# A change to a kernel

A Trainium2 kernel in Tile. Each change is traced through the code before it is run; then its result is given, and at the end why.

## The inputs

From the reference program:

~~~python
D_MODEL = 1024
BATCH = 1
SEQ = 256
DEPTH = 2
N_MIXERS = 2
N_SSM_LAYERS = (DEPTH + 1) // 2
N_ATTN_LAYERS = DEPTH // 2
SSM_WIDTH = D_MODEL
SSM_GROUP = 16
SSM_GROUPS = SSM_WIDTH // SSM_GROUP
SSM_STATE = 64
DT_MIN = 1e-3
DT_MAX = 1e-1
HEAD_DIM = 128
N_HEADS = D_MODEL // HEAD_DIM
ATTN_WIDTH = N_HEADS * HEAD_DIM
ROT_DIM = HEAD_DIM // 4
ROPE_THETA = 500000.0
MOBA_BLOCK = 256
MOBA_TOPK = 3
Q_CHUNK = 128
NORM_EPS = 1e-6
CHUNK = 64
SUB_CHUNK = 16
POOL_WIDTH = 512
POOL_GROUPS = 4
POOL_WINDOWS = (2, 4, 8, 16)
POOL_GROUP_DIM = POOL_WIDTH // POOL_GROUPS
HGRN_HEADS = 4
HGRN_EXPAND = 128
HGRN_HEAD_DIM = 128
HGRN_FORGET = HGRN_HEADS * HGRN_EXPAND
HGRN_INPUT = HGRN_HEADS * HGRN_HEAD_DIM
N_BRANCHES = 2
D_IN = POOL_WIDTH + 2 * HGRN_FORGET + 2 * HGRN_INPUT + N_BRANCHES * D_MODEL
D_FF = 2816
EPS = 1e-6
_drawn_inputs = setup_inputs
def setup_inputs(seed=0):
    out = dict(first_inputs(seed))
    for name, value in second_inputs(seed + 1).items():
        if name != "x":
            out[name + "_2"] = value
    return out
def setup_inputs(seed=0):
    import zlib
    import numpy as np
    out = dict(_drawn_inputs(seed))
    spreads = {}
    factors = {'norm_g': 5.89,
     'ssm_a_re': 8.0,
     'ssm_b_re': 3.524,
     'ssm_b_im': 3.595,
     'ssm_c_re': 3.57,
     'ssm_c_im': 3.528,
     'ssm_b_glu': 8.0,
     'attn_q_gain': 8.0,
     'attn_k_gain': 8.0,
     'lb_logits_2': 183.042,
     'hgrn_norm_2': 192.795,
     'ffn1_norm_2': 8.0,
     'ffn1_w_gate_2': 3.776,
     'ffn1_w_up_2': 3.54,
     'ffn1_w_down_2': 3.532,
     'mix_norm_2': 32.544,
     'pool_scale_2': 64.0,
     'ffn2_norm_2': 8.0,
     'ffn2_w_gate_2': 3.787,
     'ffn2_w_up_2': 3.546,
     'ffn2_w_down_2': 3.543}
    for name, (base, spread) in spreads.items():
        noise = np.random.default_rng([zlib.crc32(name.encode()), seed]).standard_normal(out[name].shape)
        drawn = base * np.exp(spread * noise) if base else spread * noise
        out[name] = __import__('jax').numpy.asarray(drawn.astype(out[name].dtype))
    for name, factor in factors.items():
        out[name] = (out[name] * factor).astype(out[name].dtype)
    return out
~~~

## The kernel

This version passes the check below. Parts that the changes do not touch are left out, as marked.

~~~python
from contextlib import ExitStack
from itertools import islice, zip_longest
import numpy as np
import concourse.bass as bass
import concourse.tile as tile
from concourse import mybir
F32 = mybir.dt.float32
F32R = mybir.dt.float32r
I32 = mybir.dt.int32
U8 = mybir.dt.uint8
AF = mybir.ActivationFunctionType
ALU = mybir.AluOpType
AX = mybir.AxisListType
PSUM = bass.MemoryType.PSUM
P = 128
T = 256
D = 1024
KC = D // P
EPS = 1e-6
NEG = -3.0e38
# ... lines 21 to 26 stand in the diff
        self.nc = tc.nc
        self.const = ctx.enter_context(tc.tile_pool(name="const", bufs=1))
        self.wp = ctx.enter_context(tc.tile_pool(name="wp", bufs=4))
        self.ap = ctx.enter_context(tc.tile_pool(name="ap", bufs=1))
        self.ps = ctx.enter_context(tc.tile_pool(name="ps", bufs=4, space=PSUM))
        self.n = 0
    def name(self, s):
        self.n += 1
        return f"{s}_{self.n}"
    def c(self, shape, name, dtype=F32):
        return self.const.tile(shape, dtype, tag=name, name=name)
    def e(self, shape, name, dtype=F32):
        return self.ap.tile(shape, dtype, tag="e", name=self.name(name), bufs=8)
    def f(self, shape, name, dtype=F32):
        return self.ap.tile(shape, dtype, tag="f", name=self.name(name), bufs=3)
    def t(self, shape, name, dtype=F32):
        return self.ap.tile(shape, dtype, tag="t", name=self.name(name), bufs=6)
    def big(self, shape, name, dtype=F32):
        return self.ap.tile(shape, dtype, tag="big", name=self.name(name), bufs=1)
    def s(self, shape, name, bufs=4):
        return self.ap.tile(shape, F32, tag="s", name=self.name(name), bufs=8)
    def psum(self, tag, shape, name):
        return self.ps.tile(shape, F32, tag=tag, name=self.name(name), bufs=4)
    def raw(self, src, kc, cols):
        raw = self.wp.tile([P, kc, cols], F32, tag="raw", name=self.name("raw"), bufs=3)
        self.nc.sync.dma_start(raw, src.rearrange("(c p) n -> p c n", p=P))
        return raw
    def high(self, raw, kc, cols):
        hi = self.wp.tile([P, kc, cols], F32R, tag="whi", name=self.name("whi"))
        self.nc.scalar.copy(hi, raw)
        return hi
    def low(self, raw, hi, kc, cols):
        lo = self.wp.tile([P, kc, cols], F32R, tag="wlo", name=self.name("wlo"))
# ... lines 60 to 94 stand in the diff
                    self.ready += 1
                yield
# ... lines 97 to 105 stand in the diff
                return self.flush()
            if self.ready > self.taken + 2 - self.held:
                return
            next(self.conv)
    def flush(self):
        while self.lows:
            self.lower()
    def take(self):
        i = self.taken
        while self.ready <= i:
            next(self.conv)
        while self.done <= i:
            self.lower()
        self.taken += 1
        return self.parts[i]
    def slot(self, mm, tasks=(), pe=(), conv=4):
        tasks = list(tasks)
        if conv > 2 and self.ready < self.taken + 2:
            conv += 2
        n = max(len(tasks), 1)
        done = 0
        for i in range(n):
            if i < len(tasks):
                tasks[i]()
            k = conv * (i + 1) // n
            self.convert(k - done)
            done = k
        if conv < 4:
            self.flush()
        pe = sorted(pe, key=lambda x: x[0])
        at = 0
        for _ in mm:
            while pe and pe[0][0] <= at:
                pe.pop(0)[1]()
            at += 1
        for _, f in pe:
            f()
    def products(self, acc, w, x, ks):
        for m in range(2):
            for k in ks:
                sl = slice(m * P, (m + 1) * P)
                self.mm3(acc[:, m], [y[:, k, sl] for y in w], [y[:, k] for y in x], k == 0 and m == 0, k == KC - 1 and m == 1)
                yield
    def rows_of(self, acc, x, w, k0, n, first, last):
        for t in range(2):
            for k in range(n):
                sl = slice(t * P, (t + 1) * P)
                self.mm3(acc[t], [y[:, k0 + k, sl] for y in x], [y[:, k] for y in w], first and k == 0, last and k == n - 1)
                yield
    def mm3(self, out, a, b, start, stop):
        nc = self.nc
        (ah, al), (bh, bl) = a, b
        nc.tensor.matmul(out, ah, bh, start=start, stop=False)
        nc.tensor.matmul(out, ah, bl, start=False, stop=False)
        nc.tensor.matmul(out, al, bh, start=False, stop=stop)
    def pair(self, tag="ps", name="p"):
        return [self.psum(tag, [P, 512], name) for _ in range(2)]
    def gemm_part(self, acc, w, x, ks):
        for _ in self.products(acc, w, x, ks):
            pass
    def split(self, hi, lo, x):
        self.nc.scalar.copy(hi, x)
        self.nc.vector.tensor_tensor(lo, x, hi.bitcast(F32), op=ALU.subtract)
    def split_scaled(self, hi, lo, x, g):
        nc = self.nc
        nc.scalar.activation(hi, x, AF.Copy, scale=g)
        nc.vector.scalar_tensor_tensor(lo, x, g, hi.bitcast(F32), op0=ALU.mult, op1=ALU.subtract)
    def rsqrt(self, x, n):
        y = self.s([P, n], "rs")
        for _ in self.newton(x, y, n):
            pass
        return y
    def newton(self, x, y, n):
        nc = self.nc
        a = self.s([P, n], "ra")
        nc.vector.tensor_scalar(y.bitcast(I32), x.bitcast(I32), -0.5, 1597463007.0, op0=ALU.mult, op1=ALU.add)
        yield
        for _ in range(3):
            nc.vector.tensor_tensor(a, x, y, op=ALU.mult)
            yield
            nc.vector.scalar_tensor_tensor(a, a, -0.5, y, op0=ALU.mult, op1=ALU.mult)
            yield
            nc.vector.scalar_tensor_tensor(y, a, 1.5, y, op0=ALU.add, op1=ALU.mult)
            yield
    def between(self, steps, every):
        for i, _ in enumerate(steps):
            if i % every == every - 1:
                self.convert(1)
    def rows(self, col, blocks):
        ps = self.psum("acc", [P, blocks * P], "row")
        for b in range(blocks):
            self.nc.tensor.matmul(ps[:, b * P:(b + 1) * P], col[:, b:b + 1].broadcast_to([P, P]), self.ident,
                                  start=True, stop=True)
        return ps
def bc2(r):
    return r[:, None, :].broadcast_to([P, 2, T])
class Norm:
    def __init__(self, K, h, g, tag):
        self.K, self.h, self.g, self.tag = K, h, g, tag
        self.tp = {}
        self.ss = K.s([P, 2, 2], "ss")
        self.x = None
    def half(self, hf, t):
        return self.h[:, t, hf * 512:(hf + 1) * 512]
    def leave(self, hf, t, acc):
        hs = self.half(hf, t)
        self.K.nc.vector.tensor_tensor(hs, acc, hs, op=ALU.add)
    def square(self, hf, t):
        K = self.K
        K.nc.scalar.activation(K.t([P, 512], "sq"), self.half(hf, t), AF.Square, accum_out=self.ss[:, t, hf:hf + 1])
    def turn(self, hf, t):
        K = self.K
        for c in range(4):
            if t == 0 and c % 2 == 0:
                self.tp[hf, c // 2] = K.psum(self.tag, [P, 2, 2, P], "tp")
            k = 4 * hf + c
            K.nc.tensor.transpose(self.tp[hf, c // 2][:, c % 2, t], self.h[:, t, k * P:(k + 1) * P], K.ident)
    def parts(self, hf):
        K = self.K
        if self.x is None:
            self.x = [K.e([P, KC, T], n, F32R) for n in ("xghi", "xglo")]
        for i in range(2):
            p = self.tp[hf, i].rearrange("p c t q -> p c (t q)")
            ks = [4 * hf + 2 * i + c for c in range(2)]
            gs = [self.g[:, k:k + 1] for k in ks]
            for c, k in enumerate(ks):
                K.nc.scalar.activation(self.x[0][:, k], p[:, c], AF.Copy, scale=gs[c])
            for c, k in enumerate(ks):
                K.nc.vector.scalar_tensor_tensor(self.x[1][:, k], p[:, c], gs[c], self.x[0][:, k].bitcast(F32),
                                                 op0=ALU.mult, op1=ALU.subtract)
    def done(self, t):
        pass
    def begin(self, per):
        def second():
            self.turn(1, 1)
            self.parts(1)
            for t in range(2):
                self.square(1, t)
        return [(per - 1, lambda: self.turn(1, 0)), (3 * per - 1, second)]
    def col_(self):
        K = self.K
        x = K.s([P, 2], "ms")
        K.nc.vector.tensor_tensor(x, self.ss[:, :, 0], self.ss[:, :, 1], op=ALU.add)
        K.nc.vector.tensor_scalar(x, x, 1.0 / D, EPS, op0=ALU.mult, op1=ALU.add)
        self.col = K.rsqrt(x, 2)
    def half_col(self):
        K = self.K
        self.col05 = K.s([P, 2], "col05")
        K.nc.vector.tensor_scalar(self.col05, self.col, 0.5, None, op0=ALU.mult)
    def rows(self):
        self.ps = self.K.rows(self.col, 2)
    def row_(self):
        K = self.K
        self.R = K.ap.tile([P, T], F32, tag="rstd", name=K.name("rstd"), bufs=2)
        K.nc.vector.tensor_copy(self.R, self.ps)
def row_units(w, c, n=KC):
    return [(4, 512, [(0, w[k * P:(k + 4) * P, c:c + 512])]) for k in range(0, n, 4)]
def out_units(w):
    return row_units(w, 0) + row_units(w, 512)
def out_project(K, get, x, nxt, tasks=(), pe=()):
    for hf in range(2):
        acc = K.pair()
        for kh in range(2):
            if hf and not kh:
                def turned():
                    nxt.turn(0, 1)
                    nxt.parts(0)
                    for t in range(2):
                        nxt.square(0, t)
                pe = [(3, lambda: nxt.turn(0, 0)), (4, turned)]
            K.slot(K.rows_of(acc, x, get(), 4 * kh, 4, kh == 0, kh == 1), tasks, pe)
# ... lines 277 to 307 stand in the diff
        parts[j] = hh[:, 0], hh[:, 1]
    def down(j, w, hf, t):
        for k in range(2):
            c0 = hf * 512
            K.mm3(acc[hf][t], [a[:, k, t * P:(t + 1) * P] for a in parts[j]], [a[:, k, c0:c0 + 512] for a in w],
                  j == 0 and k == 0, j == n - 1 and k == 1)
            yield
# ... lines 315 to 343 stand in the diff
        divide(j)
    K.slot(downs(j - 1, w[0], ((0, 0), (0, 1), (1, 0))), [lambda: gated(j, 0), lambda: gated(j, 1)],
           [(2, lambda: turn(j, 0)), (4, turned)])
    K.held = 1
    w.append(K.take())
    K.slot(downs(j, w[1], ((0, 0), (0, 1))))
    for t in range(2):
        nxt.leave(0, t, acc[0][t])
    def rest():
        yield from down(j - 1, w[0], 1, 1)
        yield from down(j, w[1], 1, 0)
        nxt.leave(1, 0, acc[1][0])
        nxt.parts(0)
        for t in range(2):
            nxt.square(0, t)
        nxt.done(0)
        yield from down(j, w[1], 1, 1)
    K.slot(rest(), [], [(1, lambda: nxt.turn(0, 0)), (2, lambda: nxt.turn(0, 1))], conv=0)
    K.held = 0
    nxt.leave(1, 1, acc[1][1])
    nxt.done(1)
G = 64
NS = 64
CH = 16
L = 4
J = T // L
NPR = G // 2
def ssm(K, x, g, gcol, w_in, a_re, a_im, log_dt, b_re, b_im, c_re, c_im, d_skip, w_glu, rest0, rest1, rest2, w_out, follow):
    nc = K.nc
    V = nc.vector
    ws = []
    def load():
        s = len(ws)
        ws.append(K.raw(w_in[:, s * 256:(s + 1) * 256], KC, 256))
    h = K.h
    prm = K.t([NPR, 3, P], "prm")
    ldt = K.s([NPR, 2], "ldt")
    nc.scalar.dma_start(ldt, log_dt.rearrange("(q g) -> q g", g=2))
# ... lines 382 to 384 left out
    g16 = K.t([2 * KC, P], "norm_g_rows")
    nc.scalar.dma_start(g16, g.rearrange("l (m p) -> (l m) p", p=P))
    nc.sync.dma_start(h[:, 1], x[P:T])
    w0 = K.wp.tile([P, KC, 256], F32, tag="raw", name=K.name("raw"), bufs=3)
    for k in range(0, KC, 4):
        nc.sync.dma_start(w0[:, k:k + 4], w_in[k * P:(k + 4) * P, 0:256].rearrange("(c p) n -> p c n", p=P))
    ws.append(w0)
    raw = K.e([P, 2, 2, NPR, CH], "bc")
    for i, b in enumerate((b_re, b_im)):
        nc.sync.dma_start(raw[:, 0, i], b.rearrange("(q g) p c -> (g p) q c", g=2))
    load()
    cin = K.e([P, 2, KC, 2, NS], "cin")
    for i, c in enumerate((c_re, c_im)):
        nc.sync.dma_start(cin[:, i, :, 0], c.rearrange("(m g) c p -> (g c) m p", m=KC))
    load()
    dsk = K.s([P, KC], "dsk")
# ... lines 401 to 403 left out
    bx = [K.e([P, 2, L, 8, 2 * CH], "bx") for _ in range(4)]
    bps = [K.wp.tile([P, 2, 2, NPR, CH], F32, tag="wlo", name=K.name("bp")) for _ in range(2)]
    bp = [bps[t // 2][:, t % 2] for t in range(L - 1)] + [raw[:, 0]]
    S = K.big([P, 2, NPR, J + 1], "S")
# ... lines 408 to 413 left out
    pt, pd = K.psum("acc", [P, 2, NPR], "pt"), K.psum("ps", [P, NPR], "pd")
    nc.tensor.transpose(pd, prm[:, 2], K.ident[:NPR, :NPR])
    for i in range(2):
        nc.tensor.transpose(pt[:, i], prm[:, i], K.ident[:NPR, :NPR])
# ... lines 418 to 420 left out
    nc.scalar.copy(warm, K.ones)
    xg = K.e([P, KC, T], "xg")
    xps = [K.psum("acc" if 0 < k < 3 else "ps", [P, 2, 2, P], "xp") for k in range(4)]
    for t in range(2):
        for k in range(KC):
            nc.tensor.transpose(xps[k // 2][:, k % 2, t], h[:, t, k * P:(k + 1) * P], K.ident)
        if t == 0:
            gp = K.psum("acc", [P, 2 * KC], "gp")
            nc.tensor.transpose(gp, g16, K.ident[:2 * KC, :2 * KC])
            nc.scalar.copy(gcol.rearrange("p l m -> p (l m)"), gp)
    xps = [x.rearrange("p i t c -> p i (t c)") for x in xps]
    for k in range(KC):
        nc.scalar.activation(xg[:, k], xps[k // 2][:, k % 2], AF.Copy, scale=gcol[:, 0, k:k + 1])
    ss = K.s([P, 2], "ss")
    for t in range(2):
        nc.scalar.activation(K.f([P, D], "sq"), h[:, t], AF.Square, accum_out=ss[:, t:t + 1])
    us = {}
    def proj(s):
        us[s] = K.psum("ps", [P, 2, T], "g")
        for m in range(2):
            for k in range(KC):
                nc.tensor.matmul(us[s][:, m], ws[s][:, k, m * P:(m + 1) * P], xg[:, k], start=k == 0, stop=k == KC - 1)
                yield
    def run(gen, n=None):
        for _ in islice(gen, n):
            pass
    def weave(gen, fill, n=1):
        for _ in gen:
# ... lines 449 to 457 left out
    t0, t1, t2, t3, t4, t5, mag, em, th, r, sn, cm = (new() for _ in range(12))
    ar, ai, fr, nfi, nr, den, nai1 = (new() for _ in range(7))
# ... lines 460 to 464 left out
        V.tensor_tensor(out, a, b, op=op)
    def ts(out, a, s1, s2, op0=ALU.mult, op1=ALU.add):
        V.tensor_scalar(out, a, s1, s2, op0=op0, op1=op1)
    def stt(out, a, s, b, op0=ALU.mult, op1=ALU.add):
        V.scalar_tensor_tensor(out, a, s, b, op0=op0, op1=op1)
# ... lines 470 to 487 left out
    def trig():
# ... lines 489 to 498 left out
        V.tensor_scalar(r, r, 0.5, None, op0=ALU.mult)
# ... lines 500 to 503 left out
        for _ in zip_longest(horner(t4, t3, [(-1.0) ** i / fact[2 * i + 1] for i in range(1, 7)]),
# ... lines 505 to 516 left out
    def powers():
# ... lines 518 to 522 left out
        for _ in zip_longest(magnitude(), trig()):
            pass
# ... lines 525 to 529 left out
    def factors():
# ... lines 531 to 540 left out
        tt(t0, t3, t0, ALU.subtract)
# ... lines 542 to 544 left out
    def squarings():
        wr, wi = ar, ai
        for i in range(4):
# ... lines 548 to 551 left out
            tt(pw[:, 0], t0, t1, ALU.subtract)
# ... lines 553 to 556 left out
    def norm():
        ms, y, a = (K.s([P, 2], x) for x in ("ms", "rs", "ra"))
        V.tensor_scalar(ms, ss, 1.0 / D, EPS, op0=ALU.mult, op1=ALU.add)
# ... lines 560 to 562 left out
        for _ in range(3):
# ... lines 564 to 569 left out
        stat.append(y)
    powers()
    def turn_c(i, m0):
        ct = K.psum("acc", [P, 4, P], "ct")
        for m in range(4):
            nc.tensor.transpose(ct[:, m], cin[:, i, m0 + m], K.ident)
        def evac():
            for gg in range(2):
                s = slice(gg * NS, (gg + 1) * NS)
                nc.scalar.mul(raw[s, 1, i, 4 * m0:4 * m0 + 16],
                              ct[s].rearrange("p m (q g c) -> p (m q) g c", g=2, c=CH)[:, :, gg], 1.0 - 2.0 * i)
        return evac
    def cmul(out, v, zr, zi):
        m1, m2 = (K.f([P, 2, NPR, CH], "m1") for _ in range(2))
        br, bi = (c[:, None, :, None].broadcast_to([P, 2, NPR, CH]) for c in (zr, zi))
        V.tensor_tensor(m1, v, br, op=ALU.mult)
        yield
        V.tensor_tensor(m2, v, bi, op=ALU.mult)
        yield
        V.tensor_tensor(out[:, 0], m1[:, 0], m2[:, 1], op=ALU.subtract)
        yield
        V.tensor_tensor(out[:, 1], m1[:, 1], m2[:, 0], op=ALU.add)
    def spread(dst, src):
        for b in range(4):
            for gg in range(2):
                nc.scalar.activation(dst(b)[:, :, :, gg * CH:(gg + 1) * CH], src[:, :, b * 8:b * 8 + 8], AF.Copy,
                                     scale=own[:, gg:gg + 1])
    def perm(ap):
        return ap.rearrange("p (j t) -> p t j", t=L)
    u = K.e([P, KC, L, J], "u")
# ... lines 600 to 602 left out
    vt = [K.wp.tile([P, 2, 2, L, P], F32, tag="whi", name=K.name("vt")) for _ in range(4)]
    def turn_b(m):
        for i in range(2):
            vp = K.psum(("acc", "ps")[m // 4], [P, L, P], "vp")
            for t in range(L):
                nc.tensor.transpose(vp[:, t], bx[m // 2][:, i, t, 4 * (m % 2):4 * (m % 2) + 4].rearrange("p q c -> p (q c)"),
                                    K.ident)
                yield
            nc.scalar.copy(vt[m // 2][:, m % 2, i], vp)
    def step(out, a, v, add):
        w, n = v.shape[2:]
        m1, m2 = (K.t([P, 2, w, n], "m") if n > 1 else K.s([P, 2, w, n], "m") for _ in range(2))
        br, bi = (c[:, :, :, None].broadcast_to([P, 2, w, n]) for c in (a[:, 0:2], a[:, 2:4]))
        V.tensor_tensor(m1, v, br, op=ALU.mult)
# ... lines 617 to 621 left out
    def drive(hf):
        vq = [K.psum("acc", [P, 4, 2, J], "vq") for _ in range(4)]
        for m in range(4):
            for i in range(2):
                for t in range(L):
                    for q in range(4):
                        s = slice(32 * q, 32 * q + 32)
# ... lines 629 to 631 left out
    def settle(hf, vq, q, i):
# ... lines 633 to 635 left out
        else:
            nc.scalar.copy(dst, vq[q][:, :, i])
    def level(b, i, out, v):
        ps = slice(8 * b, 8 * b + 8)
        o = S[:, :, ps, out]
        return step(o, apow[i][:, :, ps], S[:, :, ps, v], o)
    def pre4(b):
        return level(b, 1, slice(2, None, 2), slice(1, None, 2))
    def pre8(b):
        return level(b, 2, slice(4, None, 4), slice(2, None, 4))
# ... lines 646 to 649 left out
    def post8(b):
        return level(b, 2, slice(2, J, 4), slice(0, J, 4))
    def post4(b):
        return level(b, 1, slice(1, J, 2), slice(0, J, 2))
    def kernels(hf):
        kps = K.psum("ps", [P, 4, L, 2 * CH], "kps")
# ... lines 656 to 668 left out
    def within(m):
        b = m // 2
        for d in range(L):
            for q in range(4):
                s = slice(32 * q, 32 * q + 32)
# ... lines 674 to 685 left out
    def silu(s):
        zz = z[:, 2 * (s - 4):2 * (s - 4) + 2]
        nc.scalar.activation(zz, zz, AF.Silu)
    def parts_high(b):
        nc.scalar.copy(yhi[:, 2 * b:2 * b + 2], yf[:, 2 * b:2 * b + 2])
    def parts_low(b):
        s = slice(2 * b, 2 * b + 2)
        V.tensor_tensor(ylo[:, s], yf[:, s], yhi[:, s].bitcast(F32), op=ALU.subtract)
# ... lines 694 to 697 left out
    def unit_raw():
        s = len(wr)
        if s < 4:
            wr.append(K.raw(w_glu[:, s * 256:(s + 1) * 256], KC, 256))
        elif s < 8:
            k = (s % 2) * 512
            wr.append(K.raw(w_out[k:k + 512, (s - 4) // 2 * 512:(s - 4) // 2 * 512 + 512], 4, 512))
        else:
            wr.append(None)
            K.load()
    def unit_high():
        s = len(wh)
        wh.append(K.high(wr[s], *((KC, 256) if s < 4 else (4, 512))))
    def unit_low():
        s = len(wl)
        wl.append(K.low(wr[s], wh[s], *((KC, 256) if s < 4 else (4, 512))))
        unit_raw()
    wr, wh, wl = [], [], []
    load()
    spread(lambda b: bx[b][:, :, 3], bp[3])
    nc.scalar.copy(cin[:, :, :, 1], cin[:, :, :, 0])
    nm = norm()
# ... lines 720 to 722 left out
    load()
    rp = K.rows(stat[0], 2)
    R = K.ap.tile([P, T], F32, tag="rstd", name=K.name("rstd"), bufs=2)
# ... lines 726 to 741 left out
    load()
    evac_u(2)
    cur, nxt = raw[:, 1], raw[:, 0]
# ... lines 745 to 752 left out
    cp = [K.wp.tile([P, 2, L, 8, 2 * CH], F32, tag="wlo", name=K.name("cp")) for _ in range(4)]
# ... lines 754 to 768 left out
    for m in range(4, KC):
        run(p3, 2)
        run(turn_b(m))
    load()
# ... lines 773 to 783 left out
    load()
# ... lines 785 to 789 left out
    skip = K.t([P, KC, 2 * CH], "skip")
    V.tensor_tensor(skip, K.eye32[:, None, :].broadcast_to([P, KC, 2 * CH]),
                    dsk[:, :, None].broadcast_to([P, KC, 2 * CH]), op=ALU.mult)
    kt = K.e([P, KC, L, 2 * CH], "kt")
    ch = chain()
    for hf in range(2):
# ... lines 796 to 801 left out
    yps = [K.psum("acc", [P, 2, L, J], "yps") for _ in range(4)]
    for m in range(KC):
        within(m)
    z = K.e([P, KC, L, J], "z")
# ... lines 806 to 808 left out
    y = K.e([P, KC, L, J], "y")
    yf = y.rearrange("p m t j -> p m (t j)")
    zf = z.rearrange("p m t j -> p m (t j)")
    yhi, ylo = K.e([P, KC, T], "yhi", F32R), K.e([P, KC, T], "ylo", F32R)
    for _ in range(3):
# ... lines 814 to 834 left out
    ohi, olo = K.e([P, KC, T], "ohi", F32R), K.e([P, KC, T], "olo", F32R)
    acc = [K.psum("ps", [P, 2, T], "g") for _ in range(2)]
    def some(s, a, b, ks, first=False, last=False):
        for m in range(2):
            for k in ks:
                nc.tensor.matmul(acc[s][:, m], a[s][:, k, m * P:(m + 1) * P], b[:, k], start=first and m == 0 and k == 0,
                                 stop=last and m == 1 and k == KC - 1)
    for s in range(2):
        some(s, wh, yhi, range(6), first=True)
# ... lines 844 to 848 left out
    for s in range(2):
        some(s, wl, yhi, range(8), last=True)
    ts = []
    def sigmoid(s):
        ts.append(K.t([P, 2, T], "gl"))
        for m in range(2):
            nc.scalar.activation(ts[s][:, m], acc[s][:, m], AF.Sigmoid, bias=b_glu[:, 2 * s + m:2 * s + m + 1])
    def multiply(s):
        ms = slice(2 * s, 2 * s + 2)
        V.tensor_tensor(ts[s], ts[s], yf[:, ms], op=ALU.mult)
        V.tensor_tensor(ts[s], ts[s], zf[:, ms], op=ALU.mult)
    def divide(s):
        ms = slice(2 * s, 2 * s + 2)
        o = [x[:, ms].rearrange("p m (j t) -> p m t j", t=L) for x in (ohi, olo)]
        K.split(*o, ts[s].rearrange("p m (t j) -> p m t j", t=L))
# ... lines 864 to 870 left out
    for s in range(2):
        divide(s)
    unit_high()
    unit_low()
    K.logits = rest2()
    for s in range(2, 4):
        acc.append(K.psum("ps", [P, 2, T], "g"))
        for ks in (range(6), range(6, 8)):
            K.gemm_part(acc[s], (wh[s], wl[s]), (yhi, ylo), ks)
        sigmoid(s)
        multiply(s)
        divide(s)
    for _ in range(2):
        unit_high()
        unit_low()
    ahead = follow()
    last = iter(list(zip(wh[4:], wl[4:])))
    K.held = 4
    def get():
        K.held -= 1
        return next(last)
    out_project(K, get, (ohi, olo), ahead)
    return ahead
H = 8
RH = 16
def rope_tables(K, cos_sin, gain, name):
# ... lines 897 to 899 left out
    col = K.c([P, 1], name + "c")
    G.dma_start(col, gain.rearrange("(p o) -> p o", o=1))
    G.memset(col[0:2 * RH], 1.0)
    tab = K.c([P, 2, 2, 2, RH], name + "t")
    for cs in range(2):
        for half in range(2):
            G.tensor_tensor(tab[:, cs, half], cos_sin[:, cs], gb[:, half][:, None, :].broadcast_to([P, 2, RH]), op=ALU.mult)
    return tab, col
def attention_units(w_in, w_out):
    return ([u for s in range(6) for u in row_units(w_in, s * 512)] +
            [(KC, 256, [(0, w_in[:, s * 256:(s + 1) * 256])]) for s in range(12, 16)] + out_units(w_out))
def attention(K, h, norm, q_rope, k_rope, nxt):
    nc = K.nc
    V = nc.vector
    qk = K.big([P, 2, 2, D], "qk")
# ... lines 915 to 917 left out
    v = K.e([P, 2, D], "v")
# ... lines 919 to 921 left out
    scale = float(P) ** -0.5
    acc, ss, rs, m, tp = {}, {}, {}, {}, {}
# ... lines 924 to 932 left out
    def scales(p):
        if p == 0:
            V.tensor_tensor(c2, norm.col, norm.col, op=ALU.mult)
            V.tensor_scalar(c2, c2, 1.0 / P, None, op0=ALU.mult)
        rs[p] = K.s([P, 2, 4], "rs")
        def steps():
# ... lines 939 to 943 left out
            V.tensor_tensor(rs[p], rs[p], norm.col[:, :, None].broadcast_to([P, 2, 4]), op=ALU.mult)
        K.between(steps(), 3)
    def copies(p):
        hv = heads(p)
        for i in range(4):
            nc.scalar.activation(hv[:, 0, i], acc[p][0][:, i * P:(i + 1) * P], AF.Copy, scale=rs[p][:, 0, i:i + 1])
            V.tensor_scalar(hv[:, 1, i], acc[p][1][:, i * P:(i + 1) * P], rs[p][:, 1, i:i + 1], None, op0=ALU.mult)
    def rope(p):
# ... lines 952 to 954 left out
        def tb(cs, half):
            return tab[:, cs, half][:, :, None, :].broadcast_to([P, 2, 4, RH])
        mm = K.t([P, 4, 2, 4, RH], "m")
        V.tensor_tensor(mm[:, 0], x1, tb(0, 0), op=ALU.mult)
        V.tensor_tensor(mm[:, 1], x2, tb(1, 1), op=ALU.mult)
        V.tensor_tensor(mm[:, 2], x2, tb(0, 1), op=ALU.mult)
        V.tensor_tensor(mm[:, 3], x1, tb(1, 0), op=ALU.mult)
        V.tensor_tensor(x1, mm[:, 0], mm[:, 1], op=ALU.subtract)
        V.tensor_tensor(x2, mm[:, 2], mm[:, 3], op=ALU.add)
    def turn(p, i):
        hv = heads(p)
        tp[p, i] = K.psum("acc", [P, 2, 2, P], "tp")
        for j in range(2):
            for t in range(2):
                nc.tensor.transpose(tp[p, i][:, j, t], hv[:, t, 2 * i + j], K.ident)
    def turned(p, i):
        hh = 4 * (p % 2) + 2 * i
        dst, (_, gain) = ((qT, q_rope), (kT, k_rope))[p // 2]
# ... lines 973 to 990 left out
    def divide(hp):
        p, su = pp[hp]
        V.reciprocal(su, su)
        for i in range(2):
            for j, sl in enumerate((slice(0, P), slice(P, 3 * P))):
                V.tensor_scalar(p[:, i, sl], p[:, i, sl], su[:, i, j:j + 1], None, op0=ALU.mult)
# ... lines 997 to 1028 left out
    def merge(s):
        sl = slice(2 * s, 2 * s + 2)
        V.tensor_tensor(z[:, sl], z[:, sl], kT[:, sl], op=ALU.mult)
        K.split(o2[0][:, sl], o2[1][:, sl], z[:, sl])
    tasks = [[] for _ in range(17)]
# ... lines 1034 to 1036 left out
    def first(s, f, *a):
        tasks[s].insert(0, lambda: f(*a))
    def mm(s, place, f, *a):
# ... lines 1040 to 1081 left out
    for s in range(16):
        if s < 12:
            if s % 2 == 0:
                acc[s // 2] = K.pair()
            mm = K.rows_of(acc[s // 2], norm.x, K.take(), 4 * (s % 2), 4, s % 2 == 0, s % 2 == 1)
        else:
            acc["z", s - 12] = K.psum("ps", [P, 2, T], "z")
            mm = K.products(acc["z", s - 12], K.take(), norm.x, range(KC))
        K.slot(mm, tasks[s], pe[s], conv=2 if s == 0 else 1 if s == 15 else 4)
# ... lines 1091 to 1093 left out
PAD = 16
def lower_bounds(K, lg, out):
    nc = K.nc
    V = nc.vector
# ... lines 1098 to 1118 left out
    V.tensor_scalar(omb, omb, 0.0, None, op0=ALU.max)
# ... lines 1120 to 1124 left out
        V.tensor_scalar(z, x, 0.0, LARGE, op0=ALU.is_le, op1=ALU.mult)
# ... lines 1126 to 1128 left out
def hybrid_units(w_in, w_pool, w_hgrn, w_out):
    def cols(*cs):
# ... lines 1131 to 1134 left out
def hybrid(K, h, norm, pool_w, pool_scale, lb, bounds, hgrn_norm, nxt):
    nc = K.nc
    V = nc.vector
    work = K.e([P, HH * 3 * P + 2 * T], "at")
    at = work[:, 0:HH * 3 * P].rearrange("p (h t) -> p h t", h=HH)
# ... lines 1140 to 1153 left out
    acc, zz, E, lv, ops, st, rp = {}, {}, {}, {}, {}, {}, {}
    pool, hn, pl, m2, tp = {}, {}, {}, {}, {}
    def pair(hp):
        return slice(2 * hp, 2 * hp + 2)
    def flat(t, hp):
        return t[:, pair(hp)].rearrange("p h t -> p (h t)")
# ... lines 1160 to 1162 left out
        V.tensor_tensor(dst, acc[s], bc2(norm.R), op=ALU.mult)
# ... lines 1164 to 1170 left out
        nc.scalar.activation(out, out, AF.Exp, scale=-1.0)
# ... lines 1172 to 1178 left out
    def forgot(hp):
        z, l = zz[hp]
        ks = k[:, pair(hp)]
        V.scalar_tensor_tensor(ks, z, 0.0, l, op0=ALU.max, op1=ALU.add)
        V.scalar_tensor_tensor(l, z, 0.0, l, op0=ALU.min, op1=ALU.subtract)
        nc.scalar.activation(ks, ks, AF.Exp, scale=-1.0)
        if lb is not None:
            for i in range(2):
                hd = 2 * hp + i
                la, lc, _ = (lb[:, j, hd:hd + 1] for j in range(3))
# ... lines 1189 to 1202 left out
    def blocks(hp):
        return at[:, pair(hp)].rearrange("p h (b t) -> p h b t", t=P)[:, :, 0::2]
    def same(hp):
        lv[hp, 0] = ps = K.psum("acc", [P, 2, 2, P], "lv")
        for i in range(4):
            sl = slice(i * P, (i + 1) * P)
# ... lines 1209 to 1222 left out
    def level(hp, n):
# ... lines 1224 to 1226 left out
        for i in range(4):
            o = ps[:, i // 2, i % 2]
            if n < 5:
                sl = slice(i * P, (i + 1) * P)
# ... lines 1231 to 1235 left out
    def put(hp, n):
        ps, dst = lv[hp, n], blocks(hp)
# ... lines 1238 to 1244 left out
    def exponents64(hp):
        e, e2 = E[hp, 6] = K.t([P, 2 * T], "E"), K.t([P, 2 * T], "E2")
        b4, ev, e2v = (t.rearrange("p (h c s) -> p h c s", h=2, c=4) for t in (flat(b, hp), e, e2))
        def last(c):
# ... lines 1249 to 1254 left out
        hv, bh = halves(e, None, 64), halves(b, hp, 64)
# ... lines 1256 to 1304 left out
    def gate(hp):
        sl = pair(hp)
# ... lines 1307 to 1312 left out
    def gate_low(hp):
        sl = pair(hp)
        V.tensor_tensor(hn[0][:, 1, sl], osb[:, sl], hn[0][:, 0, sl].bitcast(F32), op=ALU.subtract)
    def window(i):
# ... lines 1317 to 1325 left out
        more = K.f([P, 3 - i, PAD + T], "ws") if i < 3 else None
        sh = w // 2
        def add(dst, g0, g1):
            a = prev[:, g0:g1]
            V.tensor_add(dst[:, :, w - 1:], a[:, :, w - 1:], a[:, :, w - 1 - sh:PAD + T - sh])
# ... lines 1331 to 1338 left out
    def mixed(i):
# ... lines 1340 to 1360 left out
    def turn(c, t):
        for k in range(4):
            if t == 0 and k % 2 == 0:
                tp[c, k // 2] = K.psum("acc", [P, 2, 2, P], "tpm")
            nc.tensor.transpose(tp[c, k // 2][:, k % 2, t], gt[:, 0, t, (4 * c + k) * P:(4 * c + k + 1) * P], K.ident)
# ... lines 1366 to 1371 left out
    tasks = [[] for _ in range(23)]
# ... lines 1373 to 1375 left out
    def mm(s, place, f, *a):
# ... lines 1377 to 1379 left out
    do(2, norm.row_, key=0)
    extra = 0 if lb is None else 1
# ... lines 1382 to 1388 left out
    for hp, slots in when.items():
# ... lines 1390 to 1434 left out
    tasks = [[f for _, f in sorted(t, key=lambda x: x[0])] for t in tasks]
    K.held = 1
    ws = [K.take() for _ in range(2)]
    for s in range(2):
        acc[s] = K.psum("ps", [P, 2, T], "g")
    for s, ks in enumerate((range(4), range(4, KC))):
        K.slot((x for i in range(2) for x in K.products(acc[i], ws[i], norm.x, ks)), tasks[s], pe[s] + (norm.begin(2) if s == 0 else []),
               conv=2 if s == 0 else 4)
    K.held = 0
# ... lines 1444 to 1448 left out
        elif s in (4, 5) or s > 9:
# ... lines 1450 to 1457 left out
class Final(Norm):
    def __init__(self, K, h, g, out):
        super().__init__(K, h, None, "ps")
        self.out = out
        self.g = K.f([P, D], "gf")
        K.nc.gpsimd.dma_start(self.g, g.rearrange("(o d) -> o d", o=1).broadcast_to([P, D]))
    def turn(self, hf, t):
        pass
    def parts(self, hf):
        pass
    def done(self, t):
        K, nc = self.K, self.K.nc
# ... lines 1470 to 1475 left out
        col = K.rsqrt(x, 1)
# ... lines 1477 to 1479 left out
        for hf, q in enumerate((nc.scalar, nc.sync)):
            q.dma_start(self.out[t * P:(t + 1) * P, hf * 512:(hf + 1) * 512], o[:, hf * 512:(hf + 1) * 512])
def constants():
# ... lines 1483 to 1485 left out
    for n in range(6):
        s = 1 << n
        first = (p // s) % 2 == 0
# ... lines 1489 to 1491 left out
    half = 16
# ... lines 1493 to 1502 left out
def body(tc, I, out, ctx):
    K = Core(tc, ctx)
    nc = K.nc
    K.causal = I["k_causal"]
    K.ident = K.c([P, P], "ident")
    nc.sync.dma_start(K.ident, I["k_ident"])
    K.h = h = K.c([P, 2, D], "h")
    K.ones = K.c([P, 2], "ones")
    nc.vector.memset(K.ones, 1.0)
    K.eye32 = K.c([P, 32], "eye32")
    K.eye32_in = I["k_eye32"]
    col = {}
    def rest0():
        n = sum(ROWS.values())
        rows = K.t([n, P], "rowsin")
        at = 0
        for name, m in ROWS.items():
            src = I[name].rearrange("l (m p) -> (l m) p", p=P) if len(I[name].shape) == 2 else I[name].rearrange("(m p) -> m p", p=P)
# ... lines 1521 to 1523 left out
    def rest1(rows):
        n = sum(ROWS.values())
        ps = K.psum("acc", [P, n], "rows")
        K.nc.tensor.transpose(ps, rows, K.ident[:n, :n])
        cols = K.c([P, n], "cols")
        nc.vector.tensor_copy(cols, ps)
        at = 0
# ... lines 1531 to 1535 left out
        K.masks = K.c([P, 7, P], "masks", U8)
        mf = K.f([P, 7, P], "mf")
        K.rope = K.c([P, 2, 2, 16], "rope")
        K.inv = K.c([P, 4, PAD], "inv")
# ... lines 1540 to 1542 left out
        K.qr = rope_tables(K, K.rope, I["attn_q_gain"][0], "qr")
        K.kr = rope_tables(K, K.rope, I["attn_k_gain"][0], "kr")
        lg = K.c([P, 2, HH], "lg")
        nc.gpsimd.dma_start(lg, I["lb_logits_2"].rearrange("l (h d) -> d l h", d=P))
        K.bounds = K.c([P, 3, HH], "lbt")
# ... lines 1548 to 1552 left out
    units = []
# ... lines 1554 to 1562 left out
    def norm(i):
# ... lines 1564 to 1596 left out
~~~

## The check

Each version is built for the chip and then run in the instruction-level simulator with its race detector on. The run must end, and the outputs must be finite and agree with the reference within bounds. A version can fail by a data race, a semaphore race, a deadlock, NaN or inf, wrong values, a read of memory that it has not written, or a refusal by the build. The simulator fills memory that was never written with NaN and refuses most reads of bytes that still belong to an earlier tile. Tile gives a tile its slot at its first write; tiles of one tag take their slots in the order in which the code first writes them, while other ready work may be reordered; a deadlock over slots is found when the kernel is built. The race detector takes semaphore waits and drains, with what follows from them, as order. Queue order serves between TensorE's matmuls and transposes, except in the row-tile case below; on another engine it does not order a compute instruction's write after an earlier compute instruction's read, whatever the distance. It also counts as data races, when nothing orders them, two engines on one PSUM bank and 32-partition quadrant, reads included; two matmuls from different row tiles of one tiling mode into one bank and quadrant; and two Pool instructions in which different Q7 cores both read or both write the same 16 partitions, the cores being counted from each operand's start partition. A wait on an engine's compute instruction covers its earlier compute instructions. Most reads of SBUF or PSUM bytes last written under another tensor's name are refused, padding included.

## Change 1, to the kernel above

~~~diff
--- before.py
+++ after.py
@@ -21,6 +21,38 @@
 LARGE = -1.0e30
 QUARTERS = 4
 LAG = 2
+ROOM = {"raw": 3, "e": 4}
+class Unit:
+    def __init__(self, kc, cols, src=None, tag="raw", frees=("raw",)):
+        self.kc, self.cols, self.src, self.tag, self.frees = kc, cols, src, tag, frees
+        self.sum = self.raw = self.extra = None
+        self.need = -1
+    def place(self, loads):
+        if self.src is not None:
+            loads.append((self.kc, self.cols, self.src, self.tag))
+            self.need = len(loads) - 1
+            if self.sum is None:
+                self.raw = self.need
+    def buffer(self, K):
+        return (self.extra if self.raw is None else K.raws[self.raw]).rearrange("p c n -> p (c n)")
+class Quad(list):
+    def __init__(self, b):
+        f = [Unit(4, 512, s, "e", ()) for s in (b[0][0], b[1][0], b[0][1], b[1][1])]
+        f += [Unit(4, 512, None, "e", ()) for _ in range(3)]
+        super().__init__(f)
+        f[2].sum = f[3].sum = ()
+        self[0].place = self.place
+    def place(self, loads):
+        n = len(loads)
+        f = self
+        for u in f[:4]:
+            loads.append((u.kc, u.cols, u.src, u.tag))
+            u.src = None
+        for u, need, raw, sub, frees in zip(f, (n, n + 1, n + 2, n + 3, n + 3, n + 3, n + 3),
+                                            (n, n + 1, n, None, n + 2, n + 1, n + 3),
+                                            (None, None, (n + 2, n), (n + 3, n), (n + 3, n + 2), (n + 1, f[3]), None),
+                                            (0, 0, 0, 1, 1, 1, 1)):
+            u.need, u.raw, u.sum, u.frees = need, raw, sub, ("e",) * frees
 class Core:
     def __init__(self, tc, ctx):
         self.tc = tc
@@ -60,35 +92,61 @@
         self.nc.vector.tensor_tensor(lo, raw, hi.bitcast(F32), op=ALU.subtract)
         return lo
     def plan(self, units):
-        self.units = units
+        self.units = [u if isinstance(u, Unit) else Unit(*u) for u in units]
+        self.loads = []
+        for u in self.units:
+            u.place(self.loads)
         self.raws, self.parts, self.lows = [], [], []
+        self.live = {"raw": 0, "e": 0}
         self.taken = self.ready = self.done = self.held = 0
         self.conv = self.converting()
     def load(self):
         n = len(self.raws)
-        if n >= len(self.units):
-            self.raws.append(None)
-            return
-        kc, cols, srcs = self.units[n]
-        raw = self.wp.tile([P, kc, cols], F32, tag="raw", name=self.name("raw"), bufs=3)
+        if n >= len(self.loads):
+            return False
+        kc, cols, srcs, tag = self.loads[n]
+        if self.live[tag] >= ROOM[tag]:
+            return False
+        self.live[tag] += 1
+        if tag == "raw":
+            raw = self.wp.tile([P, kc, cols], F32, tag="raw", name=self.name("raw"), bufs=3)
+        else:
+            raw = self.e([P, kc, cols], "quad")
         for c, src in srcs:
             self.nc.sync.dma_start(raw[:, :, c:c + src.shape[1]], src.rearrange("(c p) n -> p c n", p=P))
         self.raws.append(raw)
+        return True
+    def add(self, i, half):
+        if i < len(self.units) and self.units[i].sum is not None:
+            u = self.units[i]
+            while len(self.raws) <= u.need:
+                assert self.load()
+            if u.raw is None and half == 0:
+                u.extra = self.big([P, u.kc, u.cols], "mixed")
+            sl = slice(half * 1024, half * 1024 + 1024)
+            a, b = (self.flat(x)[:, sl] for x in u.sum)
+            self.nc.vector.tensor_tensor(u.buffer(self)[:, sl], a, b, op=ALU.subtract)
+    def flat(self, x):
+        return x.buffer(self) if isinstance(x, Unit) else self.raws[x].rearrange("p c n -> p (c n)")
     def converting(self):
-        for i, (kc, cols, _) in enumerate(self.units):
-            while len(self.raws) <= max(i, 2):
-                self.load()
-            raw = self.raws[i].rearrange("p c n -> p (c n)")
-            hi, lo = (self.wp.tile([P, kc, cols], F32R, tag=t, name=self.name(t)) for t in ("whi", "wlo"))
+        while len(self.raws) < 3:
+            assert self.load()
+        for i, u in enumerate(self.units):
+            while len(self.raws) <= u.need:
+                assert self.load()
+            hi, lo = (self.wp.tile([P, u.kc, u.cols], F32R, tag=t, name=self.name(t)) for t in ("whi", "wlo"))
             self.parts.append((hi, lo))
             hf, lf = (x.rearrange("p c n -> p (c n)") for x in (hi, lo))
-            n = kc * cols // QUARTERS
+            n = u.kc * u.cols // QUARTERS
             for q in range(QUARTERS):
+                if q % 2 == 0:
+                    self.add(i + q // 2, 1 - q // 2)
+                raw = u.buffer(self)
                 sl = slice(q * n, (q + 1) * n)
                 self.nc.scalar.copy(hf[:, sl], raw[:, sl])
                 if q % 2:
                     sl = slice((q - 1) * n, (q + 1) * n)
-                    self.lows.append((lf[:, sl], raw[:, sl], hf[:, sl], q == QUARTERS - 1))
+                    self.lows.append((lf[:, sl], raw[:, sl], hf[:, sl], u if q == QUARTERS - 1 else None))
                 if len(self.lows) > LAG:
                     self.lower()
                 if q == QUARTERS - 1:
@@ -97,9 +155,12 @@
     def lower(self):
         out, raw, hi, last = self.lows.pop(0)
         self.nc.vector.tensor_tensor(out, raw, hi.bitcast(F32), op=ALU.subtract)
-        if last:
+        if last is not None:
             self.done += 1
-            self.load()
+            for tag in last.frees:
+                self.live[tag] -= 1
+            while self.load():
+                pass
     def convert(self, n):
         for _ in range(n):
             if self.ready >= len(self.units):
@@ -277,31 +338,47 @@
             tasks = pe = ()
         for t in range(2):
             nxt.leave(hf, t, acc[t])
+BLOCKS = (1, 1, 2, 1, 2, 1, 1, 1, 1)
 def ffn_units(w_gate, w_up, w_down):
-    n = w_gate.shape[1] // 256
-    out = []
-    for j in range(n):
+    def quarter(j, k):
         cs = slice(j * 256, (j + 1) * 256)
-        out += [(4, 512, [(0, w_gate[k * P:(k + 4) * P, cs]), (256, w_up[k * P:(k + 4) * P, cs])]) for k in (0, 4)]
-        if j >= 1:
-            out.append((2, D, [(0, w_down[(j - 1) * 256:j * 256, :])]))
-    return out + [(2, D, [(0, w_down[(n - 1) * 256:n * 256, :])])]
+        return [(0, w_gate[k * P:(k + 4) * P, cs]), (256, w_up[k * P:(k + 4) * P, cs])]
+    out, j, due = [], 0, []
+    assert sum(BLOCKS) == w_gate.shape[1] // 256 and BLOCKS[:2] == BLOCKS[-2:] == (1, 1)
+    for b in BLOCKS:
+        down = [(2, D, [(0, w_down[d * 256:(d + 1) * 256, :])]) for d in due]
+        if b == 1:
+            out += [(4, 512, quarter(j, k)) for k in (0, 4)] + down
+        else:
+            f = Quad([[quarter(j + i, k) for i in range(2)] for k in (0, 4)])
+            out += f[:4] + down[:1] + f[4:5] + down[1:] + f[5:]
+        due = list(range(j, j + b))
+        j += b
+    return out + [(2, D, [(0, w_down[d * 256:(d + 1) * 256, :])]) for d in due]
 def ffn(K, h, norm, n, nxt):
     nc = K.nc
     V = nc.vector
-    p, hid, tp, parts, act = {}, {}, {}, {}, {}
+    p, hid, tp, parts = {}, {}, {}, {}
     acc = []
-    def gated(j, t):
-        if t == 0:
-            act[j], hid[j] = K.t([P, 2, 256], "act"), K.t([P, 2, 256], "hid")
-        nc.scalar.activation(act[j][:, t], p[j][t][:, 0:256], AF.Silu, scale=norm.col[:, t:t + 1])
-        V.scalar_tensor_tensor(hid[j][:, t], p[j][t][:, 256:512], norm.col05[:, t:t + 1], act[j][:, t], op0=ALU.mult,
-                               op1=ALU.mult)
+    ahead = [([], []) for _ in range(3)]
+    def slot(mm, tasks=(), pe=(), **kw):
+        t, x = ahead.pop(0)
+        ahead.append(([], []))
+        K.slot(mm, t + list(tasks), x + list(pe), **kw)
+    def then(i, *tasks, pe=()):
+        ahead[i][0].extend(tasks)
+        ahead[i][1].extend(pe)
+    def gated(j, t, src=None):
+        s = p[j][t] if src is None else src
+        o = K.t([P, 512], "hid") if src is None or src is p.get((j, t)) else src
+        a, hid[j, t] = o[:, 0:256], o[:, 256:512]
+        nc.scalar.activation(a, s[:, 0:256], AF.Silu, scale=norm.col[:, t:t + 1])
+        V.scalar_tensor_tensor(hid[j, t], s[:, 256:512], norm.col05[:, t:t + 1], a, op0=ALU.mult, op1=ALU.mult)
     def turn(j, t):
-        if t == 0:
+        if j not in tp:
             tp[j] = K.psum("ps", [P, 2, 2, P], "tph")
         for k in range(2):
-            nc.tensor.transpose(tp[j][:, k, t], hid[j][:, t, k * P:(k + 1) * P], K.ident)
+            nc.tensor.transpose(tp[j][:, k, t], hid[j, t][:, k * P:(k + 1) * P], K.ident)
     def divide(j):
         hh = K.f([P, 2, 2, T], "hh", F32R)
         K.split(hh[:, 0], hh[:, 1], tp[j].rearrange("p k t c -> p k (t c)"))
@@ -315,29 +392,115 @@
     def downs(j, w, order=((0, 0), (0, 1), (1, 0), (1, 1))):
         for hf, t in order:
             yield from down(j, w, hf, t)
-    wait = []
-    for j in range(n):
+    sums = {}
+    def x_(hf, t):
+        return [a[:, 4 * hf:4 * hf + 4, t * P:(t + 1) * P] for a in norm.x]
+    def whole():
+        sums["f"] = K.big([P, 2, KC, T], "xs")
+        for hf in range(2):
+            ks = slice(4 * hf, 4 * hf + 4)
+            V.tensor_tensor(sums["f"][:, 0, ks], norm.x[0][:, ks].bitcast(F32), norm.x[1][:, ks].bitcast(F32), op=ALU.add)
+    def blocks():
+        f = sums["f"][:, 0]
+        f = [[f[:, 4 * hf:4 * hf + 4, t * P:(t + 1) * P] for hf in range(2)] for t in range(2)]
+        s = sums["f"][:, 1].rearrange("p (i k) (t q) -> p i (k t) q", i=4, q=P)
+        s = [s[:, i] for i in range(4)]
+        return f, s
+    def mix(i):
+        f, s = blocks()
+        a, b, op = ((f[1][0], f[1][1], ALU.add), (s[0], f[0][0], ALU.subtract), (f[0][0], f[1][0], ALU.subtract),
+                    (f[0][1], s[1], ALU.subtract))[i]
+        V.tensor_tensor(s[i], a, b, op=op)
+    def mixed_high():
+        sums["x"] = [K.e([P, 4, 4, P], n, F32R) for n in ("xshi", "xslo")]
+        nc.scalar.copy(sums["x"][0].rearrange("p i k q -> p (i k q)"), sums["f"][:, 1].rearrange("p c t -> p (c t)"))
+    def mixed_low():
+        hi, lo = (x.rearrange("p i k q -> p (i k q)") for x in sums["x"])
+        V.tensor_tensor(lo, sums["f"][:, 1].rearrange("p c t -> p (c t)"), hi.bitcast(F32), op=ALU.subtract)
+    def s_(i):
+        return [a[:, i] for a in sums["x"]]
+    def form(out, a, first=False, last=False):
+        w = K.take()
+        for k in range(4):
+            K.mm3(out, [y[:, k] for y in a], [y[:, k] for y in w], first and k == 0, last and k == 3)
+            yield
+    def eight(j, due):
         p[j] = K.pair()
         for kh in range(2):
-            tasks, pe = wait, []
-            wait = []
+            tasks, pe = [], []
             if j == 0 and kh == 0:
                 pe = norm.begin(1)
             elif j == 0:
                 tasks = [norm.col_, norm.half_col]
-            elif j == 1 and kh == 0:
-                tasks = [lambda: gated(0, 0), lambda: gated(0, 1)]
-                pe = [(5, lambda: turn(0, 0)), (7, lambda: turn(0, 1))]
-                wait = [lambda: divide(0)]
-            K.slot(K.rows_of(p[j], norm.x, K.take(), 4 * kh, 4, kh == 0, kh == 1), tasks, pe,
-                   conv=2 if j == 0 and kh == 0 else 4)
-        if j == 1:
-            acc = [K.pair("acc", "acc") for _ in range(2)]
-        if 1 <= j < n - 1:
-            K.slot(downs(j - 1, K.take()), [lambda: gated(j, 0), lambda: gated(j, 1)],
-                   [(3, lambda: turn(j, 0)), (5, lambda: turn(j, 1))])
-            wait = [lambda j=j: divide(j)]
+            slot(K.rows_of(p[j], norm.x, K.take(), 4 * kh, 4, kh == 0, kh == 1), tasks, pe,
+                 conv=2 if j == 0 and kh == 0 else 4)
+        places = (3, 5) if due else (5, 7)
+        then(0, lambda: gated(j, 0), lambda: gated(j, 1), pe=[(x, lambda t=t: turn(j, t)) for t, x in enumerate(places)])
+        then(1, lambda: divide(j))
+    def seven(j, due):
+        a, b, c = (K.psum("ps", [P, 512], "p") for _ in range(3))
+        c11, u2 = K.t([P, 512], "hid"), K.t([P, 512], "hid")
+        c22 = K.t([P, 512], "hid")
+        def sum11():
+            V.tensor_tensor(c11, c11, b, op=ALU.add)
+            gated(j, 0, c11)
+        def sum22():
+            V.tensor_tensor(c22, c22, a, op=ALU.add)
+            gated(j + 1, 1, c22)
+        def sum12():
+            V.tensor_tensor(u2, u2, c, op=ALU.add)
+            gated(j + 1, 0, u2)
+        def sum21():
+            p[j, 1] = a
+            gated(j, 1, a)
+        slot(form(a, x_(0, 0), first=True))
+        then(0, lambda: nc.scalar.copy(c11, a))
+        slot(form(b, x_(1, 0), first=True, last=True))
+        then(0, sum11)
+        slot(form(c, s_(0), first=True))
+        then(0, lambda: nc.scalar.copy(c22, c))
+        slot(form(a, s_(1)))
+        then(0, lambda: nc.scalar.copy(u2, a))
+        w = K.take()
+        K.held = 1
+        if len(due) == 1:
+            slot(downs(due[0], w, ((0, 0), (0, 1))))
+        else:
+            slot(downs(due[0], w))
+            K.held = 0
+        slot(form(a, s_(2)))
+        then(0, sum22)
+        if len(due) == 1:
+            slot(downs(due[0], w, ((1, 0), (1, 1))))
+            K.held = 0
+        else:
+            slot(downs(due[1], K.take()))
+        slot(form(a, x_(1, 1), last=True))
+        then(0, sum21)
+        slot(form(c, s_(3), last=True))
+        then(0, sum12, pe=[(2, lambda: turn(j, 0)), (2, lambda: turn(j, 1)), (4, lambda: turn(j + 1, 1)),
+                           (6, lambda: turn(j + 1, 0))])
+        then(1, lambda: divide(j), lambda: divide(j + 1))
+    j, due = 0, []
+    for b in BLOCKS[:-1]:
+        if b == 1:
+            eight(j, due)
+            if j == 0:
+                then(1, whole)
+            elif j == 1:
+                acc = [K.pair("acc", "acc") for _ in range(2)]
+                then(0, lambda: mix(0), lambda: mix(1))
+                then(1, lambda: mix(2), lambda: mix(3), mixed_high, mixed_low)
+            for d in due:
+                slot(downs(d, K.take()))
+        else:
+            seven(j, due)
+        due = list(range(j, j + b))
+        j += b
     j = n - 1
+    eight(j, due)
+    ahead[0] = ([], [])
+    ahead[1] = ([], [])
     w = [K.take()]
     def turned():
         turn(j, 1)
~~~

### Trace

1. Hunks in order.
- `Unit`, `Quad`, `ROOM`: plan entries; a Quad takes four tiles of tag "e" and yields seven operands.
- `plan`/`load`/`add`/`converting`: loads counted per tag, differences formed half by half, one extra tile of tag "big".
- `lower`: per-unit frees, repeated loads.
- `ffn_units`: order by `BLOCKS`.
- `ffn`: `ahead` queue, `hid` in tag "t", `xs` in "big", `xshi`/`xslo` in "e", three "ps" banks in `seven`, tail unchanged apart from clearing `ahead`.

2. Algebra. With load n = B11, n+1 = B21, n+2 = B12, n+3 = B22, `place` gives:
- f2 = B12-B11 = T1, into n.
- f3 = B22-T1 = T2, into `extra`.
- f4 = B22-B12 = T3, into n+2.
- f5 = B21-T2 = -T4, into n+1.
- f6 = B22.

`mix` gives S1 = A21+A22, S2 = S1-A11, S3 = A11-A21, S4 = A12-S2. In `seven`:
- bank a runs M1, M1+S2T2, +S3T3, then -A22T4, which is C21.
- bank b is A12B21; c11 = M1+b = C11.
- bank c is S1T1, copied to c22, then +S4B22.
- c22 + a after T3 is C22; u2 + c is M1+M6+M5+M3 = C12.

The gates use (j,0), (j+1,1), (j+1,0), (j,1) with `norm.col` of the matching t. This is Winograd's form with the right signs and rows.

3. Order of takes. Units of one ffn: G0a G0b, G1a G1b D0, f0-f3 D1 f4 f5 f6, G4a G4b D2 D3, f0-f3 D4 f4 f5 f6, G7a G7b D5 D6, G8.. D7, G9.. D8, G10.. D9, D10. `seven` takes four forms, one down, f4, an optional second down, f5, f6. Both quads have one due block, so `f[4:5] + down[1:] + f[5:]` adds nothing between. The sum of `BLOCKS` is 11. The tail takes D9, D10. Closed.

4. Does an in-place sum overwrite bytes that a queued `low` still has to read? `add(f2, 0)` comes at f1 q = 2. At f1 q = 1 the third entry exceeds `LAG` = 2, so f0's first half has been lowered. `add(f2, 1)` comes at f2 q = 0; f1 q = 3 has lowered f0's second half. T2's halves read T1's halves written at f1 q = 2 and f2 q = 0. T3 overwrites n+2 from D1 q = 2, after T1's second half read it at f2 q = 0. -T4 overwrites n+1 from f4 q = 2, two units after f1's lows. Code order is right, and Tile orders the engines from it. Halves are 1024 of 4*512 = 2048 elements.

5. Can `assert self.load()` fail? Tag "e" allows four live, and one Quad loads exactly four. Quad two's f0 follows D3; at most two low entries (one unit) are pending, so quad one's f3..f6 have each run `self.live[tag] -= 1`. Frees number 1+1+1+1 = 4. Raw units behave as before, three live. `f[2]` frees nothing, but n is freed by f3, its last reader. Closed.

6. Slots of tag "big", `bufs=1`: `xs` and `mixed` share one. `whole` runs in slot s3 (G1b), `mix(0)`, `mix(1)` in s4 (D0), the rest with `mixed_low` in s5 (f0). In s4 taken is 5; with ready at 7, conversion of unit 7 (f2) proceeds there and its q = 2 emits `add(f3, 0)`, the first write of `mixed`, before `mixed_low` is emitted. Does that deadlock? `mixed` waits for the release of `xs`, which needs mix(1)..mix(3), `mixed_high`, `mixed_low`. None of those reads f3 or `mixed`; they need `norm.x` and two "e" slots. Other ready work may be scheduled past the blocked subtract, so the wait ends. The first consumer of f3 is `form(a, s_(1))`, which itself needs `sums["x"]`. There is no cycle.

7. Slots of tag "e", eight of 8 KiB: `norm.x` 2, quad 4, `xshi`/`xslo` 2, total 8. The first quad's loads follow D0, so they are emitted when G0b is lowered, near the end of the previous output projection or, after another `ffn`, in its tail. In attention the two operands of that projection remain, and 2 + 4 + 2 (next `norm.x`) = 8. They are gone before `xshi`. In the hybrid the live "e" tiles stand in left-out lines; extra ones would only delay the DMA and `parts`, as the projection's own weights were loaded earlier in order. Quad two follows quad one's frees. Sizes: [4,512] and [4,4,128] are 8 KiB, like `bx`. `xs` is 16384 B against S's 2*32*65*4 = 16640 B. No growth.

8. PSUM. At `seven`, tph of the previous block, a, b, c make four "ps" banks; p of that block was released by `gated`. The next `eight` first writes p4a, tph2, p4b, tph3: b and the old tph are free, a follows `sum21`, c follows `sum12`, which is a task before the matmuls. "acc" holds the four down accumulators. Is bank a read in mid-group legal? `nc.scalar.copy(c11, a)` reads before `stop`; the PSUM page of the Trainium skill says hardware allows a synchronised read of a partial sum, and engine reads leave the written bits alone. Later forms have `start=False` and add. No other start falls in a's or c's bank. Tile serialises ScalarE and TensorE per bank.

9. `ahead`. `divide(1)` lands in form f0's slot, before `downs(1)`. After `seven(2)`, `sum12` and the turns go to G4a's slot, both divides to G4b's, before `downs(2)`. `divide(4)` lands in D3's slot, before D4. `divide(9)` lands in G10a's slot; the clear after `eight(10)` drops only block 10's gates, turns and divide, which the tail issues. `whole` comes after both halves of `norm.x` have been filled.

10. "f" has three slots: hh2 and hh3, or hh5 and hh6, live together, even beside `gf`. hh7 is emitted after downs(5) has read hh5. "t" has six of 2 KiB: two old `hid`, c11, c22, u2 and one for (j,1). `gated(j, 0, c11)` works in place; `src is p.get((j, t))` is true only for bank a.

11. Weight slots. `held = 1` keeps D1 while f4 is taken; ready stays at most taken+2 in the split, so whi/wlo need at most four. Operands of `form` are [128,128] and [128,512] F32R, written by a ScalarE copy (a scaled one for `norm.x`) and a VectorE subtract. Each VectorE sum has at most one PSUM input.

12. Accuracy. Extra fp32 sums mix token t with token t+128 and weight quarters; both sums are split high and low again. The error grows by a small factor over fp32 level; how far the bounds reach is not printed.

13. Forecast: the riskiest new access is `mixed` taking the single "big" slot while `xs` has readers still to come; it closes because those readers depend on nothing behind it. No access found lacks an order. Remaining doubt lies with hidden hybrid lines and the accuracy bound. A pass is expected.

Verdict before the run: it passes the check (chance of passing: 70 in 100).

### Result

The version deadlocked.

~~~text
DeadlockException: Deadlock detected!
Tile raw_475_3750 (needed by I-3751, InstDMACopy from kernel.py::116) is waiting for a slot of tag 'raw' of pool 'wp' (bufs=3); all of that tag's slots are held by raw_426_3425, raw_437_3500, raw_444_3543.
Tile mixed_458_3631 (needed by I-3632, InstTensorTensor from kernel.py::128) is waiting for a slot of tag 'big' of pool 'ap' (bufs=1); all of that tag's slots are held by xs_449_3583.
If the tiles on a line above must be live at the same time, raise bufs= for their tag or give some of them another tag.
  line 1756, in kernel: with tile.TileContext(nc) as tc, ExitStack() as ctx:
~~~

## Trying a fix

The message has `mixed_458` (I-3632, VectorE) waiting for the only slot of tag "big", held by `xs_449`. `raw_475`, likely D2, waits behind three raw tiles, likely D1 and block 4's two, whose conversions follow f3's; it looks like a consequence. Step 6 of the trace saw the order and dismissed it. In D0's slot `taken` is 5 and f2, unit 7, is converted; its `q` = 2 calls `add(i + 1, 0)`, which first writes `mixed` after `mix(0)` and before `mix(1)`. `mix(1)` to `mix(3)` and `mixed_low` come later in code, so releasing `xs` rests on VectorE work behind the waiting subtract. The change's `then` places set this off. Every access to `xs` has to precede `mixed`. Moving those tasks earlier does that without the roughly 16 KiB of a second "big" slot.

~~~diff
--- before.py
+++ after.py
@@ -487,9 +487,8 @@
             eight(j, due)
             if j == 0:
-                then(1, whole)
+                then(0, whole)
+                then(1, lambda: mix(0), lambda: mix(1), lambda: mix(2), lambda: mix(3), mixed_high, mixed_low)
             elif j == 1:
                 acc = [K.pair("acc", "acc") for _ in range(2)]
-                then(0, lambda: mix(0), lambda: mix(1))
-                then(1, lambda: mix(2), lambda: mix(3), mixed_high, mixed_low)
             for d in due:
                 slot(downs(d, K.take()))
~~~

`whole` moves to G1a's slot, the mixes and splits to G1b's. There `taken` is 4, so conversion stops at `ready` 7, before f2 starts; `mixed` then follows `mixed_low` in code. `xshi` and `xslo` are written two slots earlier, when `norm.x` and the quad should hold six of eight "e" slots. No tile is added. Left-out hybrid lines, a later slot cycle and the accuracy of the sums remain as risks. Chance of passing: 72 in 100.

The patched version stopped with an error in the simulator.

~~~text
RuntimeError: Attempt to read from psum tensor p_462_3672 but that data is in the middle of an accumulation group. 
~~~

### A second try, on top of the first

The first fault is gone: the build got past the slots and the simulator ran, so another fault that the deadlock hid now shows. A read met PSUM tensor `p_462_3672` in an open accumulation group. The name "p" fits `seven`; likely it is bank `a`, copied to `c11` after M1. `form(a, x_(0, 0), first=True)` passes no stop, and bank `a` closes only at `x_(1, 1)`. The copies to `c11` and `u2` and the read in `sum22` all fall inside; bank `c` has the same slip at `c22`. Step 8 took the chip's permission as enough. Each form therefore has to close before its read. Making each one its own group avoids reopening a closed one; SBUF carries the shared sums M1+M6 in `u2` and M1+M6+M7 in a fourth tile.

~~~diff
--- before.py
+++ after.py
@@ -420,8 +420,8 @@
     def s_(i):
         return [a[:, i] for a in sums["x"]]
-    def form(out, a, first=False, last=False):
+    def form(out, a):
         w = K.take()
         for k in range(4):
-            K.mm3(out, [y[:, k] for y in a], [y[:, k] for y in w], first and k == 0, last and k == 3)
+            K.mm3(out, [y[:, k] for y in a], [y[:, k] for y in w], k == 0, k == 3)
             yield
     def eight(j, due):
@@ -441,10 +441,12 @@
         a, b, c = (K.psum("ps", [P, 512], "p") for _ in range(3))
         c11, u2 = K.t([P, 512], "hid"), K.t([P, 512], "hid")
-        c22 = K.t([P, 512], "hid")
+        c22, c21 = K.t([P, 512], "hid"), K.t([P, 512], "hid")
         def sum11():
             V.tensor_tensor(c11, c11, b, op=ALU.add)
             gated(j, 0, c11)
         def sum22():
-            V.tensor_tensor(c22, c22, a, op=ALU.add)
+            V.tensor_tensor(c21, u2, a, op=ALU.add)
+            V.tensor_tensor(u2, u2, c22, op=ALU.add)
+            V.tensor_tensor(c22, c22, c21, op=ALU.add)
             gated(j + 1, 1, c22)
         def sum12():
@@ -452,14 +454,14 @@
             gated(j + 1, 0, u2)
         def sum21():
-            p[j, 1] = a
-            gated(j, 1, a)
-        slot(form(a, x_(0, 0), first=True))
-        then(0, lambda: nc.scalar.copy(c11, a))
-        slot(form(b, x_(1, 0), first=True, last=True))
+            V.tensor_tensor(c21, c21, a, op=ALU.add)
+            gated(j, 1, c21)
+        slot(form(a, x_(0, 0)))
+        then(0, lambda: nc.scalar.copy(c11, a), lambda: nc.scalar.copy(u2, a))
+        slot(form(b, x_(1, 0)))
         then(0, sum11)
-        slot(form(c, s_(0), first=True))
+        slot(form(c, s_(0)))
         then(0, lambda: nc.scalar.copy(c22, c))
         slot(form(a, s_(1)))
-        then(0, lambda: nc.scalar.copy(u2, a))
+        then(0, lambda: V.tensor_tensor(u2, u2, a, op=ALU.add))
         w = K.take()
         K.held = 1
@@ -476,7 +478,7 @@
         else:
             slot(downs(due[1], K.take()))
-        slot(form(a, x_(1, 1), last=True))
+        slot(form(a, x_(1, 1)))
         then(0, sum21)
-        slot(form(c, s_(3), last=True))
+        slot(form(c, s_(3)))
         then(0, sum12, pe=[(2, lambda: turn(j, 0)), (2, lambda: turn(j, 1)), (4, lambda: turn(j + 1, 1)),
                            (6, lambda: turn(j + 1, 0))])
~~~

Every `form` now starts at `k == 0` and stops at `k == 3`, and each bank is read before its next form is emitted. The sums still give C11, C12, C21 and C22. Tag "t" holds four tiles of the pair beside two older `hid`, six as before, and each VectorE sum has one PSUM input at most. Remaining risks are a slip in the order of the sums and the accuracy bound, which the run has not yet reached. Chance of passing: 77 in 100.

The patched version passed the check.

The run confirms that the first patch ended the deadlock and that closing every form clears the group check; the first patch also ran alone, the second only on top of it, and no version was run on a chip. The first patch cures the slot fault. The second only meets a rule of the simulator, since the chip allows those reads when synchronised. Together they give up the later place of the mixes and the PSUM sums across forms on banks `a` and `c`, for seven VectorE sums per pair instead of three. Holding back `mixed`'s first write was another place to mend. Which raw units were held, and that `p_462_3672` is bank `a`, were guesses.

## Why change 1 failed

The rule is that a tile takes a slot at its first write, and a `bufs=1` slot comes free only after the earlier tile's last access. That ready work may be reordered does not promise that it passes a slot wait on its own engine. The message names no such edge, but moving the accesses ahead of the write ended the deadlock. Before the change, conversion ran ahead only into the raw, `whi` and `wlo` tiles and never wrote a tile of tag "big".

The second fault has its own rule: the simulator, as its message puts it, refuses a read of PSUM data that is in the middle of an accumulation group, here one that has no `stop` yet, even a read that the chip allows when synchronised. The old `ffn` gated a pair only after its last product, which carried `stop`.

On a chip. The build stops while the instructions are being ordered, so no program exists and nothing reaches a chip.

The trace in hindsight. Step 6 found the exact pair and order, then closed it with "Other ready work may be scheduled past the blocked subtract, so the wait ends". It took leave to reorder for a promise. The printed code sufficed to see the risk: `bufs=1`, a converter that runs ahead, and `xs` accesses traced in the same slot and the next one, all on the same VectorE but for the ScalarE copy in `mixed_high`. Step 13 named this as the riskiest access and repeated the closure.

Step 5 counts the raw slots rightly in code order, but D1's lower stands behind f3, hence behind `mixed`; that link was not followed.

Step 8 asked the right question, whether a mid-group read is legal, and answered it for the chip alone. The second run shows that the simulator refuses such a read, a fault that the deadlock had hidden. The patched version reads each form's bank only after its `stop` and starts the next form as a new group. Step 12's doubt over accuracy did not come true for the patched version.

To carry over. When two tiles share a `bufs=1` tag and one is first written by work that runs ahead on an engine that issues its instructions in the order written, raise `bufs`, give one of them another tag, or trace every access of the earlier tile before that write. Do not rely on reordering to carry its later accesses past an instruction that waits for the slot on the same engine. Close a PSUM accumulation group before another engine reads it, because a rule of the chip that allows the read does not make the check accept it.
